# A change to a kernel

A Trainium2 kernel in raw Bass. Each change is traced through the code before it is run; then its result is given, and at the end why.

## The inputs

From the reference program:

~~~python
D_MODEL = 1024
BATCH = 1
SEQ = 512
DEPTH = 1
N_META = 16
ATT_HEADS = 4
ATT_HEAD_DIM = 64
ATT_V_DIM = 2 * ATT_HEAD_DIM
REC_HEADS = 4
REC_DK = 128
REC_DV = 128
ATT_WIDTH = ATT_HEADS * ATT_V_DIM
REC_WIDTH = REC_HEADS * REC_DV
MIX_WIDTH = ATT_WIDTH + REC_WIDTH
COL_SIZES = (
    ATT_HEADS * 2 * ATT_HEAD_DIM,
    ATT_HEADS * 2 * ATT_HEAD_DIM,
    ATT_WIDTH,
    REC_HEADS * REC_DK,
    REC_HEADS * REC_DK,
    REC_WIDTH,
    REC_WIDTH,
)
IN_COLS = sum(COL_SIZES)
SPLIT_POINTS = tuple(int(v) for v in np.cumsum(COL_SIZES)[:-1])
Q_BLOCK = 128
REC_CHUNK = 64
ROPE_THETA = 10000.0
PEER_HEADS = 8
PEER_QUERY_DIM = 256
N_KEYS = 128
N_EXPERTS = N_KEYS * N_KEYS
PEER_TOPK = 16
PEER_BLOCK = 128
EPS = 1e-6
CHUNK = 64
N_HEADS_SB = 8
HEAD_DIM_SB = 64
D_SB = N_HEADS_SB * HEAD_DIM_SB
N_GROUPS_SGU = 8
GROUP_DIM_SGU = 64
D_SGU = N_GROUPS_SGU * GROUP_DIM_SGU
SGU_CHUNK = 128
IN_WIDTHS = (D_SB, D_SB, D_SB, D_SB, D_SGU, D_SGU, D_SGU, D_MODEL, D_MODEL)
def setup_inputs(seed=0):
    out = dict(first_inputs(seed))
    for name, value in second_inputs(seed + 1).items():
        if name != "x":
            out[name + "_2"] = value
    return out
def setup_inputs(seed=0):
    import zlib
    import numpy as np
    out = dict(_drawn_inputs(seed))
    spreads = {}
    factors = {'rec_norm_w': 9.238,
     'diff_lambda_k2': 5.903,
     'diff_subln_w': 2.716,
     'sgu_ln_g_2': 3.324,
     'sgu_ln_b_2': 3.339,
     'b_spatial_2': 2.982,
     'diff_lambda_q1': 2.971,
     'ffn_norm_w': 3.597}
    for name, (base, spread) in spreads.items():
        noise = np.random.default_rng([zlib.crc32(name.encode()), seed]).standard_normal(out[name].shape)
        drawn = base * np.exp(spread * noise) if base else spread * noise
        out[name] = __import__('jax').numpy.asarray(drawn.astype(out[name].dtype))
    for name, factor in factors.items():
        out[name] = (out[name] * factor).astype(out[name].dtype)
    return out
~~~

## The kernel

This version passes the check below. Parts that the changes do not touch are left out, as marked.

~~~python
from contextlib import ExitStack
import numpy as np
import concourse.bass as bass
from concourse import mybir
ALU = mybir.AluOpType
ACT = mybir.ActivationFunctionType
AXX = mybir.AxisListType.X
F32 = mybir.dt.float32
U32 = mybir.dt.uint32
I32 = mybir.dt.int32
P = 128
D = 1024
KT = D // P
SEQ = 512
NB = SEQ // P
NM = 16
T = NM + SEQ
W = 512
HA, DH = 4, 64
HR = 4
LEVELS = 7
HP = 8
NK = 128
TOP = 16
SLOTS = HP * TOP
RING = 8
H2, DH2 = 8, 64
NG, GC = 8, 64
EPS = 1e-6
NEG = -1e30
FMIN = -3.4028234663852886e38
LAM0 = 0.2
RA = RB = 3
CHUNKS = ["ak", "av", "rf", "ri", "aq", "rq", "rg", "o0", "o1", "p0", "p1", "p2", "p3",
          "q2", "k2", "v2", "za", "ub", "vb", "zb", "ga0", "ga1", "gb0", "gb1", "up0", "up1", "w0", "w1"]
WIN_AT = {"aq": 0, "ak": 1, "av": 2, "rq": 3, "rf": 4, "ri": 5, "rg": 6}
WIN2_AT = {n: i for i, n in enumerate(["q2", "k2", "v2", "za", "ub", "vb", "zb", "ga0", "ga1", "gb0", "gb1"])}
JOBS_A = [("ak", 5), ("av", 5), ("rf", 5), ("ri", 5), ("aq", 4), ("rq", 4), ("rg", 4)]
JOBS_B = [("trA", 10), ("rotk", 5), ("rotq", 4)]
# ... lines 40 to 66 left out
def ends(jobs):
    at, out = 0, {}
    for name, n in jobs:
        at += n
        out[name] = at
    return out
A_END = ends(JOBS_A)
B_END = ends(JOBS_B)
class Arena:
    def __init__(self, tensor, at, end):
        self.tensor, self.at, self.end = tensor, at, end
    def take(self, n):
        ap = self.tensor[:, self.at:self.at + n]
        self.at += n
        assert self.at <= self.end, (self.at, self.end)
        return ap
def cut(ap, *dims):
    names = "abcd"[:len(dims)]
    return ap.rearrange(f"p ({' '.join(names)}) -> p {' '.join(names)}", **dict(zip(names, dims)))
def build(nc, t, out):
    ctx = ExitStack()
    with ctx:
        def sb(name, words, dt=F32):
            return ctx.enter_context(nc.sbuf_tensor(name, [P, words], dt))
        def sem(name):
            return ctx.enter_context(nc.semaphore(name))
        pa = [ctx.enter_context(nc.psum_tensor(f"pa{i}", [P, 512], F32)) for i in range(RA)]
        pb = [ctx.enter_context(nc.psum_tensor(f"pb{i}", [P, 512], F32)) for i in range(RB)]
        py = [ctx.enter_context(nc.psum_tensor(f"py{i}", [P, 512], F32)) for i in range(2)]
        ident = sb("ident", P)[:, :]
        h = cut(sb("h", NB * D)[:, :], NB, D)
        wbuf = cut(sb("wbuf", 2 * KT * W)[:, :], 2, KT, W)
        small = Arena(sb("small", 768), 0, 768)
        KB = 256
        area = sb("area", 39700)
# ... lines 102 to 148 left out
        AT = cut(p1.take(NB * W), NB, W)
        o_rec = cut(p1.take(NB * W), NB, W)
        S = p1.take(W)
# ... lines 152 to 160 left out
        wT = cut(p1.take(2 * 640), 2, 640)
        mixT = cut(area[:, word(_qr):word(_qr) + KT * SEQ], KT, SEQ)
        sq = S
        p2 = Arena(area, 0, 39700)
        xn = cut(p2.take(NB * D), NB, D)
        _xnt = p2.take(KT * SEQ)
        xnT = cut(_xnt, KT, SEQ)
        qp = cut(p2.take(4 * SEQ), 4, SEQ)
        skT = cut(p2.take(2 * HP * NK), 2 * HP, NK)
        tk = Arena(area, word(_xnt), word(_xnt) + 8192)
        sc = cut(p2.take(NB * 2 * HP * NK), NB, 2 * HP, NK)
        ur = cut(p2.take(RING * D), RING, D)
        vr_ = cut(p2.take(RING * D), RING, D)
        ffnw = p2.take(D)
        dg = cut(p2.take(RING * P), RING, P)
        hid = cut(tk.take(2 * SLOTS), 2, SLOTS)
        idxu = cut(tk.take(2 * SLOTS).bitcast(I32), 2, SLOTS)
        iru = cut(p2.take(2 * RING).bitcast(I32), 2, RING)
        irv = cut(p2.take(2 * RING).bitcast(I32), 2, RING)
        d8 = p2.take(RING)
        dots = tk.take(SLOTS)
        gate = cut(tk.take(2 * SLOTS), 2, SLOTS)
        sv = cut(tk.take(2 * HP * TOP), 2 * HP, TOP)
        si = cut(tk.take(2 * HP * TOP).bitcast(U32), 2 * HP, TOP)
        sif = cut(tk.take(2 * HP * TOP), 2 * HP, TOP)
        s2 = tk.take(NK)
        cand = cut(tk.take(HP * TOP * TOP), HP, TOP, TOP)
        c2 = tk.take(TOP * TOP)
        ts_ = cut(tk.take(HP * TOP), HP, TOP)
        pos = cut(tk.take(HP * TOP).bitcast(U32), HP, TOP)
        pi = cut(tk.take(HP * TOP).bitcast(U32), HP, TOP)
        pif = cut(tk.take(2 * HP * TOP), 2, HP * TOP)
        oh = tk.take(HP * TOP * TOP)
        e01 = cut(tk.take(2 * HP * TOP), 2, HP * TOP)
        gsum = tk.take(2 * HP)
        iota = small.take(TOP)
        finw1 = tk.take(D)
        zero = p2.take(P)
        p3 = Arena(area, 0, 39700)
        _ht = p3.take(KT * SEQ)
        hT = cut(_ht, KT, SEQ)
        o2 = cut(_ht[:, 0:NB * W], NB, W)
        _q2 = p3.take(2 * 4 * SEQ)
        q2T = cut(_q2[:, 0:2048], 4, SEQ)
        k2T = cut(_q2[:, 2048:4096], 4, SEQ)
        mT = cut(_q2, KT, SEQ)
        v2 = cut(p3.take(NB * W), NB, W)
# ... lines 208 to 237 left out
        a_full, a_free = sem("a_full"), sem("a_free")
        b_full, b_free = sem("b_full"), sem("b_free")
        act_s, dve_s = sem("act_s"), sem("dve_s")
        pool_s = sem("pool_s")
# ... lines 242 to 250 left out
        fv = sem("fv")
        u_free, v_free = sem("u_free"), sem("v_free")
        u_full = [sem(f"u_full{i}") for i in range(RING)]
        v_full = [sem(f"v_full{i}") for i in range(RING)]
        idx_ready, dots_ready, hid_ready = sem("idx_ready"), sem("dots_ready"), sem("hid_ready")
        gexp, gmax = sem("gexp"), sem("gmax")
        dg_ready = sem("dg_ready")
# ... lines 258 to 264 left out
        CP = 16 * 2
        CQ = 16 * 4
        @block.sync
        def _(sp):
# ... lines 269 to 275 left out
            for n, c in enumerate(CHUNKS):
                slot = wbuf[:, n % 2, :, :]
                if n >= 2:
                    last = CHUNKS[n - 2]
                    if last in A_END:
                        sp.wait_ge(a_full, A_END[last])
                    else:
                        sp.wait_ge(b_full, B_END[last])
# ... lines 284 to 301 left out
                if c == "p0":
                    sp.wait_ge(b_free, B_END["o1"])
                    sp.dma_start(skT, t["skT"]).then_inc(ld_p, 16)
                    sp.dma_start(ffnw, t["ffnw"].broadcast_to([P, D])).then_inc(ld_p, 16)
                if c == "k2":
                    sp.wait_ge(a_free, A_END["sc3"])
                    sp.dma_start(finw1, t["finw1"].broadcast_to([P, D])).then_inc(ld_p, 16)
                    sp.wait_ge(h1_done, 1)
                    sp.dma_start(lng, t["lng"].broadcast_to([P, W])).then_inc(ld_q, 16)
# ... lines 311 to 318 left out
        def _(pe):
            na, nb, nw, wl = [0], [0], [0], [0, 0]
            def a_bank():
                n = na[0]
                if n >= RA:
                    pe.wait_ge(a_free, n - RA + 1)
                na[0] += 1
                return pa[n % RA]
            def b_bank():
                n = nb[0]
                if n >= RB:
                    pe.wait_ge(b_free, n - RB + 1)
                nb[0] += 1
                return pb[n % RB]
            def chunk(n_dma=1):
                n = nw[0]
                wl[n % 2] += 16 * n_dma
                pe.wait_ge(w_in_sem[n % 2], wl[n % 2])
                nw[0] += 1
                return wbuf[:, n % 2, :, :]
            def at(name_a=None, name_b=None):
                if name_a:
                    assert na[0] == A_END[name_a], (name_a, na[0], A_END[name_a])
                if name_b:
                    assert nb[0] == B_END[name_b], (name_b, nb[0], B_END[name_b])
            def mm(o, l, r, start, stop):
                return nc.tensor.matmul(o, l, r, start=start, stop=stop, skip_group_check=True)
            def cols_real(w, src, lo, bank):
                for i in range(4):
                    ps = bank()
                    for k in range(KT):
                        last = mm(ps[:, 0:SEQ], w[:, k, P * i:P * (i + 1)], src[:, k, lo:lo + SEQ], k == 0, k == KT - 1)
                    last.then_inc(a_full, 1)
                return last
            def cols_meta(w):
                ps = a_bank()
                for i in range(4):
                    for k in range(KT):
                        last = mm(ps[:, NM * i:NM * (i + 1)], w[:, k, P * i:P * (i + 1)], aT[:, k, 0:NM],
                                  k == 0, k == KT - 1)
                last.then_inc(a_full, 1)
                return last
            def rows_real(w, src, lo):
                for b in range(NB):
                    ps = a_bank()
                    for k in range(KT):
                        last = mm(ps[:, :], src[:, k, lo + P * b:lo + P * (b + 1)], w[:, k, :], k == 0, k == KT - 1)
                    last.then_inc(a_full, 1)
            def rows_meta(w):
                ps = a_bank()
                for k in range(KT):
                    last = mm(ps[0:NM, :], aT[:, k, 0:NM], w[:, k, :], k == 0, k == KT - 1)
                last.then_inc(a_full, 1)
# ... lines 372 to 390 left out
            for i in range(HA):
                mm(b_bank()[:, 0:SEQ], rotm, raw[:, i, NM:T], True, True).then_inc(b_full, 1)
            ps = b_bank()
            for i in range(HA):
# ... lines 395 to 406 left out
            cols_real(w, aT, NM, a_bank)
            pe.wait_ge(a_free, A_END["aq"])
            for i in range(HA):
                mm(b_bank()[:, 0:SEQ], rotm, raw[:, i, NM:T], True, True).then_inc(b_full, 1)
            w = chunk()
            rows_real(w, aT, NM)
# ... lines 413 to 415 left out
            def scores(b, hh):
                lo = NM if b == NB - 1 else 0
                for part in range(2):
                    rows = slice(DH * part, DH * (part + 1))
                    mm(b_bank()[:, 0:NM + P * (b + 1) - lo], qT[rows, hh, P * b:P * (b + 1)],
                       kT[rows, hh, lo:NM + P * (b + 1)], True, True).then_inc(b_full, 1)
                for part in range(2 if lo else 0):
                    rows = slice(DH * part, DH * (part + 1))
                    mm(b_bank()[:, 0:NM], qT[rows, hh, P * b:P * (b + 1)], kT[rows, hh, 0:NM],
                       True, True).then_inc(b_full, 1)
            def sums(n, b, hh):
                pe.wait_ge(wt_ready, n + 1)
                ww = wts[:, n % 2, :]
                tiles = [ww[:, 0:P]] + [ww[:, NM + P * j:NM + P * (j + 1)] for j in range(b + 1)]
                for lo in range(0, len(tiles), 4):
# ... lines 431 to 433 left out
                    last.then_inc(a_full, 1)
                pe.wait_ge(a_free, A_END[f"wt{b}{hh}"])
                ps = a_bank()
                vcols = slice(P * hh, P * (hh + 1))
# ... lines 438 to 460 left out
            for b in [4] + list(range(NB)):
# ... lines 462 to 465 left out
                last.then_inc(a_full, 1)
            pe.wait_ge(a_free, A_END["kdt"])
            ps = b_bank()
            for hh in range(HR):
# ... lines 470 to 505 left out
            for b in range(NB):
                pe.wait_ge(xn_done, b + 1)
                for g in range(2):
# ... lines 509 to 512 left out
                    last.then_inc(a_full, 1)
            pe.wait_ge(a_free, A_END["xnt"])
            pe.wait_ge(ld_p, CP)
            for i in range(4):
                w = chunk()
                cols_real(w, xnT, 0, a_bank)
                pe.wait_ge(a_free, A_END[f"p{i}"])
                for b in range(NB):
                    ps = a_bank()
                    for j in range(4):
                        last = mm(ps[:, P * j:P * (j + 1)], qp[:, j, P * b:P * (b + 1)], skT[:, 4 * i + j, :], True, True)
                    last.then_inc(a_full, 1)
                at(f"sc{i}")
            for b in range(NB):
                if b:
                    pe.wait_ge(y_free, b)
                for c in range(2):
                    mm(py[c][:, :], ident, h[:, b, W * c:W * (c + 1)], True, False)
                with pe.Fori(0, SLOTS // RING) as it:
                    for s in range(RING):
                        if s % 4 == 0:
                            pe.wait_ge(dg_ready, it * 2 + (b * (SLOTS // 4) + s // 4 + 1))
                        pe.wait_ge(v_full[s], it * 16 + (b * (SLOTS // RING) * 16 + 16))
                        for c in range(2):
                            last = nc.tensor.matmul(py[c][:, :], dg[:, s, :], vr_[:, s, W * c:W * (c + 1)],
                                                    start=False, stop=False, skip_group_check=True)
                        last.then_inc(v_free, 1)
                for c in range(2):
                    last = mm(py[c][:, :], zero, h[:, b, W * c:W * (c + 1)], False, True)
                last.then_inc(y_full, 1)
            for b in range(NB):
                pe.wait_ge(rows_done, 5 + b + 1)
                for g in range(2):
                    ps = b_bank()
                    for k in range(4):
                        last = nc.tensor.transpose(ps[:, P * k:P * (k + 1)],
# ... lines 549 to 559 left out
            def scores2(b, hh):
                rows = slice(DH2 * (hh % 2), DH2 * (hh % 2 + 1))
                mm(b_bank()[:, 0:P * (b + 1)], q2T[rows, hh // 2, P * b:P * (b + 1)], k2T[rows, hh // 2, 0:P * (b + 1)],
                   True, True).then_inc(b_full, 1)
            scores2(*pairs2[0])
            for n, (b, hh) in enumerate(pairs2):
# ... lines 566 to 571 left out
                last.then_inc(a_full, 1)
                pe.wait_ge(a_free, A_END[f"w2{b}{hh}"])
                ps = a_bank()
                for j in range(b + 1):
# ... lines 576 to 593 left out
            at("yt")
            pe.wait_ge(a_free, A_END["yt"])
            for j in range(2):
                w = chunk(2)
# ... lines 598 to 613 left out
            at("mt")
            pe.wait_ge(a_free, A_END["mt"])
            for j in range(2):
                w = chunk()
# ... lines 618 to 624 left out
        def _(act):
            na, own = [0], [0]
            fn = nc.scalar.activation
            def bank():
                act.wait_ge(a_full, na[0] + 1)
                na[0] += 1
                return pa[(na[0] - 1) % RA]
            def step(ins):
                own[0] += 1
                ins.then_inc(act_s, 1)
                act.wait_ge(act_s, own[0])
            def empty(dst, func=ACT.Copy, cols=slice(0, 512), rows=slice(0, P), scale=1.0, view=None):
                ps = bank()[rows, cols]
                if view:
                    ps = view(ps)
                fn(dst, ps, func, scale=scale).then_inc(a_free, 1)
            act.wait_ge(ld_x, 32)
            act.wait_ge(dve_s, 1)
            for b in range(NB):
                fn(an[:, b, :], h[:, b, :], ACT.Square, accum_out=ss[:, b:b + 1])
# ... lines 645 to 695 left out
            for l in range(LEVELS):
# ... lines 697 to 699 left out
                fn(e3[:, :, half:], e3[:, :, half:], ACT.Exp)
                fn(e3[:, :, 0:half], e3[:, :, 0:half], ACT.Exp, scale=-1.0).then_inc(ex_done, 1)
            act.wait_ge(d_done, LEVELS + 1)
            fn(ex, ex, ACT.Exp)
# ... lines 704 to 717 left out
            act.wait_ge(ms_done, 4)
            fn(rt[:, 0:NB], ss[:, 0:NB], ACT.Sqrt).then_inc(rt_done, 1)
            for b in range(NB):
                for g in range(2):
                    empty(xnT[:, 4 * g:4 * g + 4, P * b:P * (b + 1)], view=lambda x: cut(x, 4, P))
            for i in range(4):
                for j in range(4):
                    empty(qp[:, j, :])
                for b in range(NB):
                    empty(sc[:, b, 4 * i:4 * i + 4, :], view=lambda x: cut(x, 4, P))
            for b in range(NB + 1):
                if b < NB:
                    act.wait_ge(gmax, b + 1)
                    fn(gate[:, b % 2, :], gate[:, b % 2, :], ACT.Exp).then_inc(gexp, 1)
                if b < NB:
                    act.wait_ge(dots_ready, b + 1)
                    fn(dots, dots, ACT.Gelu).then_inc(hid_ready, 1)
            act.wait_ge(y_free, NB)
            for b in range(NB):
                last = fn(xn[:, b, :], h[:, b, :], ACT.Square, accum_out=ss[:, b:b + 1])
            last.then_inc(sq_done, 1)
            act.wait_ge(ms_done, 5)
            fn(rt[:, 0:NB], ss[:, 0:NB], ACT.Sqrt).then_inc(rt_done, 1)
            act.wait_ge(h1_done, 1)
            for b in range(NB):
                last = fn(an2[:, b, :], h[:, b, :], ACT.Square, accum_out=ss[:, b:b + 1])
# ... lines 744 to 792 left out
        def _(dve):
            nb_, own = [0], [0]
            V = nc.vector
            def bank():
                dve.wait_ge(b_full, nb_[0] + 1)
                nb_[0] += 1
                return pb[(nb_[0] - 1) % RB]
            def emptied(ins):
                ins.then_inc(b_free, 1)
                dve.wait_ge(b_free, nb_[0])
            def step(ins):
                own[0] += 1
                ins.then_inc(dve_s, 1)
                dve.wait_ge(dve_s, own[0])
            def mean_root(k, n, count):
                V.tensor_scalar(ss[:, 0:n], ss[:, 0:n], 1.0 / count, EPS, ALU.mult, ALU.add).then_inc(ms_done, 1)
                dve.wait_ge(rt_done, k)
                V.reciprocal(rs[:, 0:n], rt[:, 0:n]).then_inc(rs_done, 1)
                dve.wait_ge(rs_done, k)
            def copy_level(l):
                for b in range(NB):
                    emptied(V.copy_predicated(cut(AT[:, b, :], HR, P),
                                              masks[:, l, :].bitcast(I32).unsqueeze(1).broadcast_to([P, HR, P]),
                                              cut(bank()[:, :], HR, P)))
# ... lines 817 to 825 left out
            step(V.reduce_sum(lamt[:, 0:1], lam_in[:, 0, :], AXX))
            V.reduce_sum(lamt[:, 1:2], lam_in[:, 2, :], AXX).then_inc(prm_d, 1)
            V.memset(kmt, 0.0)
            V.memset(S, 0.0)
# ... lines 830 to 837 left out
            for b in [4] + list(range(NB)):
                n = NM if b == 4 else P
                lo = 0 if b == 4 else NM + P * b
                for g in range(2):
                    ps = cut(bank()[:, :], 4, P)[:, :, 0:n]
                    emptied(V.tensor_tensor(aT[:, 4 * g:4 * g + 4, lo:lo + n], ps,
                                    normw[:, 4 * g:4 * g + 4].unsqueeze(2).broadcast_to([P, 4, n]), ALU.mult))
            dve.wait_ge(a_free, A_END["ak"])
            step(V.tensor_tensor(kT, raw, cosT.unsqueeze(1).broadcast_to([P, HA, T]), ALU.mult))
            for i in range(HA):
# ... lines 848 to 853 left out
            emptied(V.tensor_tensor(kT[:, :, 0:NM], kT[:, :, 0:NM], cut(St[:, 0:HA * NM], HA, NM), ALU.add))
            dve.wait_ge(a_free, A_END["rf"])
            for i in range(HR):
                for x in (_kr[:, SEQ * i:SEQ * (i + 1)], kmt[:, NM * i:NM * (i + 1)]):
# ... lines 858 to 870 left out
            step(last)
            dve.wait_ge(a_free, A_END["aq"])
            step(V.tensor_tensor(qT, raw[:, :, NM:T], cosT[:, NM:T].unsqueeze(1).broadcast_to([P, HA, SEQ]), ALU.mult))
            for i in range(HA):
# ... lines 875 to 878 left out
            for b in range(NB):
                nk = NM + P * (b + 1)
                dl = NM + P * b
                for hh in range(HA):
# ... lines 883 to 891 left out
                    step(V.tensor_reduce(mx[:, 0, :], es[:, :, 0:nk], AXX, ALU.max))
                    V.tensor_scalar(nm[:, 0, :], mx[:, 0, :], -(DH ** -0.5), None, ALU.mult).then_inc(mx_done, 1)
                    dve.wait_ge(e_done, n + 1)
                    step(V.reciprocal(rr[:, 0, :], rsum[:, 0, :]))
                    step(V.tensor_scalar(rr[:, 0, 1:2], rr[:, 0, 1:2], lam, -1.0, ALU.mult, ALU.mult))
                    if n >= 2:
                        dve.wait_ge(a_free, A_END[f"wt{(n - 2) // HA}{(n - 2) % HA}"])
                    step(V.tensor_scalar(es[:, 0, 0:nk], es[:, 0, 0:nk], rr[:, 0, 0:1], None, ALU.mult))
                    V.scalar_tensor_tensor(wts[:, n % 2, 0:nk], es[:, 1, 0:nk], rr[:, 0, 1:2], es[:, 0, 0:nk],
                                           ALU.mult, ALU.add).then_inc(wt_ready, 1)
                    n += 1
            for l in range(LEVELS):
# ... lines 904 to 917 left out
                V.tensor_tensor(x3[:, :, half:], e3[:, :, half:], q3[:, :, half:], ALU.mult)
                V.tensor_tensor(x3[:, :, 0:half], e3[:, :, 0:half], k3[:, :, 0:half], ALU.mult).then_inc(x_ready, 1)
            for l in (LEVELS - 1, LEVELS):
                copy_level(l)
# ... lines 922 to 925 left out
            V.tensor_tensor(ex.rearrange("p (n s) -> p n s", s=P), c3[:, :, P - 1:P].broadcast_to([P, HR * NB, P]), c3,
                            ALU.subtract).then_inc(d_done, 1)
            dve.wait_ge(ex_done, LEVELS + 1)
            V.tensor_tensor(_qr, _qr, x0, ALU.mult)
# ... lines 930 to 935 left out
            for b in range(NB - 1):
                ps = bank()
                dve.wait_ge(a_full, A_END[f"ro{b}"])
                elb = el[:, 0:16].rearrange("p (h b) -> p h b", b=NB)[:, :, b:b + 1].broadcast_to([P, HR, P])
                step(V.tensor_tensor(cut(S, HR, P), cut(S, HR, P), elb, ALU.mult))
# ... lines 941 to 943 left out
            for k, (rows, end) in enumerate(((o_att, "o33"), (o_rec, "ro3"))):
                dve.wait_ge(a_free, A_END[end])
                flat = (o_att, o_rec)[k].rearrange("p b n -> p (b n)")
                step(V.tensor_tensor(cum, flat, flat, ALU.mult))
# ... lines 948 to 964 left out
                for b in range(NB):
                    emptied(V.tensor_tensor(h[:, b, W * j:W * (j + 1)], h[:, b, W * j:W * (j + 1)], bank()[:, :], ALU.add))
            dve.wait_ge(sq_done, 2)
            mean_root(4, NB, D)
            dve.wait_ge(ld_p, CP)
            for b in range(NB):
                V.scalar_tensor_tensor(xn[:, b, :], h[:, b, :], rs[:, b:b + 1], ffnw, ALU.mult, ALU.mult)\
                    .then_inc(xn_done, 1)
            dve.wait_ge(xn_done, NB)
            dve.wait_ge(a_free, A_END["sc3"])
            def topk(b):
                for i in range(2 * HP):
                    row = sc[:, b, i, :]
                    step(V.max(sv[:, i, 0:8], row))
                    V.max_index(si[:, i, 0:8], sv[:, i, 0:8], row)
                    step(V.match_replace(s2, sv[:, i, 0:8], row, FMIN))
                    step(V.max(sv[:, i, 8:16], s2))
                    step(V.max_index(si[:, i, 8:16], sv[:, i, 8:16], s2))
                step(V.tensor_copy(sif, si))
                sv2 = sv.rearrange("p (h a) k -> p h a k", a=2)
                sf2 = sif.rearrange("p (h a) k -> p h a k", a=2)
                dims = [P, HP, TOP, TOP]
                step(V.tensor_tensor(cand, sv2[:, :, 0, :].unsqueeze(3).broadcast_to(dims),
                                     sv2[:, :, 1, :].unsqueeze(2).broadcast_to(dims), ALU.add))
                for i in range(HP):
                    row = cand[:, i, :, :].rearrange("p a b -> p (a b)")
                    step(V.max(ts_[:, i, 0:8], row))
                    V.max_index(pos[:, i, 0:8], ts_[:, i, 0:8], row)
                    step(V.match_replace(c2, ts_[:, i, 0:8], row, FMIN))
                    step(V.max(ts_[:, i, 8:16], c2))
                    step(V.max_index(pos[:, i, 8:16], ts_[:, i, 8:16], c2))
                g3 = cut(gate[:, b % 2, :], HP, TOP)
                V.tensor_tensor(g3, ts_, ts_[:, :, 0:1].broadcast_to([P, HP, TOP]), ALU.subtract).then_inc(gmax, 1)
                for a in range(2):
                    if a == 0:
                        step(V.tensor_scalar(pi, pos, 4, None, ALU.logical_shift_right))
                    else:
                        step(V.tensor_scalar(pi, pos, TOP - 1, None, ALU.bitwise_and))
                    step(V.tensor_copy(cut(pif[:, a, :], HP, TOP), pi))
                    o4 = cut(oh, HP, TOP, TOP)
                    step(V.tensor_tensor(cut(oh, SLOTS, TOP), pif[:, a, :].unsqueeze(2).broadcast_to([P, SLOTS, TOP]),
                                         iota.unsqueeze(1).broadcast_to([P, SLOTS, TOP]), ALU.is_equal))
                    step(V.tensor_tensor(o4, o4, sf2[:, :, a, :].unsqueeze(2).broadcast_to(dims), ALU.mult))
                    step(V.tensor_reduce(e01[:, a, :], cut(oh, SLOTS, TOP), AXX, ALU.add))
                V.scalar_tensor_tensor(idxu[:, b % 2, :], e01[:, 0, :], float(NK), e01[:, 1, :], ALU.mult, ALU.add)\
                    .then_inc(idx_ready, 1)
                dve.wait_ge(gexp, b + 1)
                step(V.tensor_reduce(gsum[:, 0:HP], g3, AXX, ALU.add))
                step(V.reciprocal(gsum[:, HP:2 * HP], gsum[:, 0:HP]))
                step(V.tensor_tensor(g3, g3, gsum[:, HP:2 * HP].unsqueeze(2).broadcast_to([P, HP, TOP]), ALU.mult))
            V.memset(zero, 0.0).then_inc(v_free, RING)
            V.memset(d8, 0.0).then_inc(u_free, RING)
            dve.wait_ge(u_free, RING)
            for stage in range(NB + 1):
                if stage < NB:
                    topk(stage)
                bb, bv = stage, stage - 1
                with dve.Fori(0, SLOTS // RING) as it:
                    if stage < NB:
                        for s in range(RING):
                            dve.wait_ge(u_full[s], it * 16 + (bb * (SLOTS // RING) * 16 + 16))
                            V.tensor_tensor_reduce(ur[:, s, :], ur[:, s, :], xn[:, bb, :], 1.0, 0.0, ALU.mult, ALU.add,
                                                   d8[:, s:s + 1]).then_inc(u_free, 1)
                        dve.wait_ge(u_free, it * RING + (RING + bb * SLOTS + RING))
                        V.tensor_copy(dots[:, bass.ds(it * RING, RING)], d8).then_inc(fv, 1)
                        dve.wait_ge(fv, it + (bb * (SLOTS // RING) + 1))
                    if stage:
                        for half in range(2):
                            dve.wait_ge(v_free, it * RING + (bv * SLOTS + 4 * half + 4))
                            V.tensor_tensor(dg[:, 4 * half:4 * half + 4, :], ident.unsqueeze(1).broadcast_to([P, 4, P]),
                                            hid[:, bv % 2, bass.ds(it * RING + 4 * half, 4)].unsqueeze(2)
                                            .broadcast_to([P, 4, P]), ALU.mult).then_inc(dg_ready, 1)
                if stage < NB:
                    dve.wait_ge(fv, (bb + 1) * (SLOTS // RING))
                    V.memset(d8, 0.0).then_inc(dots_ready, 1)
                    dve.wait_ge(hid_ready, bb + 1)
                    step(V.tensor_tensor(hid[:, bb % 2, :], dots, gate[:, bb % 2, :], ALU.mult))
                if stage:
                    dve.wait_ge(y_full, stage)
                    for c in range(2):
                        last = V.tensor_copy(h[:, bv, W * c:W * (c + 1)], py[c][:, :])
                    last.then_inc(y_free, 1)
            dve.wait_ge(sq_done, 3)
            mean_root(5, NB, D)
            dve.wait_ge(ld_p, CP + 16)
            for b in range(NB):
                last = V.scalar_tensor_tensor(h[:, b, :], h[:, b, :], rs[:, b:b + 1], finw1, ALU.mult, ALU.mult)
# ... lines 1052 to 1059 left out
            dve.wait_ge(ld_q, CQ)
            dve.wait_ge(a_free, A_END["vb"])
            vflat = vb.rearrange("p b n -> p (b n)")
            NGB = NB * NG
# ... lines 1064 to 1075 left out
            step(V.tensor_tensor(cut(vc, NB, W), cut(vc, NB, W), lng.unsqueeze(1).broadcast_to([P, NB, W]), ALU.mult))
            V.tensor_tensor(vb, cut(vc, NB, W), lnb.unsqueeze(1).broadcast_to([P, NB, W]), ALU.add).then_inc(ln_v, 1)
            step(V.memset(ones, 1.0))
            n = 0
            for b in range(NB):
                nk = P * (b + 1)
                for hh in range(H2):
# ... lines 1083 to 1093 left out
                    step(V.tensor_tensor_scan(rcs[:, 0:nk][:, ::-1], ones[:, 0:nk], rc[:, ::-1], 0.0, ALU.mult, ALU.add))
                    V.tensor_tensor(z[:, 0:nk], z[:, 0:nk], rcs[:, 0:nk], ALU.subtract).then_inc(wl_ready, 1)
                    n += 1
            dve.wait_ge(a_free, A_END["o237"])
            for b in range(NB):
                ps = bank()
# ... lines 1100 to 1121 left out
        def _(pool):
            steps = 0
            for stage in range(NB + 1):
                bu, bv = stage, stage - 1
                if stage < NB:
                    pool.wait_ge(idx_ready, stage + 1)
                per = (stage < NB) + (stage > 0)
                with pool.Fori(0, SLOTS // (2 * RING)) as it:
                    for turn in range(2):
                        at = it * (2 * RING) + turn * RING
                        if stage < NB:
                            nc.gpsimd.tensor_copy(iru[:, turn, :], idxu[:, bu % 2, bass.ds(at, RING)]).then_inc(pool_s, 1)
                        if stage:
                            nc.gpsimd.tensor_copy(irv[:, turn, :], idxu[:, bv % 2, bass.ds(at, RING)]).then_inc(pool_s, 1)
                        pool.wait_ge(pool_s, it * (2 * per) + (steps + per * (turn + 1)))
                        nc.gpsimd.nop(nofuse=True)
                        for s in range(RING):
                            if stage < NB:
                                pool.wait_ge(u_free, it * (2 * RING) + (bu * SLOTS + turn * RING + s + 1))
                                nc.gpsimd.nop(nofuse=True)
                                nc.gpsimd.indirect_dma_start(ur[:, s, :], None, t["peer_u"], bass.IndirectOffsetOnAxis(
                                    ap=iru[:, turn, s:s + 1].bitcast(U32), axis=0)).then_inc(u_full[s], 16)
                            if stage:
                                pool.wait_ge(v_free, it * (2 * RING) + (bv * SLOTS + turn * RING + s + 1))
                                nc.gpsimd.nop(nofuse=True)
                                nc.gpsimd.indirect_dma_start(vr_[:, s, :], None, t["peer_v"], bass.IndirectOffsetOnAxis(
                                    ap=irv[:, turn, s:s + 1].bitcast(U32), axis=0)).then_inc(v_full[s], 16)
                steps += (SLOTS // RING) * per
def word(ap):
    return ap.offset
def shape_constants():
# ... lines 1153 to 1158 left out
    half = DH // 2
# ... lines 1160 to 1177 left out
def kernel(**inputs):
# ... lines 1179 to 1202 left out
    for name, a in arrays.items():
        a = c(a)
        feed[f"in_{name}"] = a
        t[name] = nc.dram_tensor(f"in_{name}", a.shape, mybir.dt.from_np(a.dtype), kind="ExternalInput").ap()
    out = nc.dram_tensor("out_0", (SEQ, D), F32, kind="ExternalOutput").ap()
# ... lines 1208 to 1211 left out
~~~

## The check

Each version is built for the chip and then run in the instruction-level simulator with its race detector on. The run must end, and the outputs must be finite and agree with the reference within bounds. A version can fail by a data race, a semaphore race, a deadlock, NaN or inf, wrong values, a read of memory that it has not written, or a refusal by the build. The simulator fills memory that was never written with NaN and refuses most reads of bytes that still belong to an earlier tile.

## Change 1, to the kernel above

~~~diff
--- before.py
+++ after.py
@@ -18,12 +18,14 @@
 W = 512
 HA, DH = 4, 64
 HR = 4
+HEAD_STEPS = 24
 LEVELS = 7
 HP = 8
 NK = 128
 TOP = 16
 SLOTS = HP * TOP
 RING = 8
+ROUNDS = SLOTS // RING
 H2, DH2 = 8, 64
 NG, GC = 8, 64
 EPS = 1e-6
@@ -167,35 +169,36 @@
         xnT = cut(_xnt, KT, SEQ)
         qp = cut(p2.take(4 * SEQ), 4, SEQ)
         skT = cut(p2.take(2 * HP * NK), 2 * HP, NK)
-        tk = Arena(area, word(_xnt), word(_xnt) + 8192)
-        sc = cut(p2.take(NB * 2 * HP * NK), NB, 2 * HP, NK)
+        sc = cut(p2.take(NB * 2 * HP * NK), NB, 2 * HP * NK)
         ur = cut(p2.take(RING * D), RING, D)
         vr_ = cut(p2.take(RING * D), RING, D)
-        ffnw = p2.take(D)
-        dg = cut(p2.take(RING * P), RING, P)
-        hid = cut(tk.take(2 * SLOTS), 2, SLOTS)
-        idxu = cut(tk.take(2 * SLOTS).bitcast(I32), 2, SLOTS)
+        _ffn = p2.take(D)
+        ffnw = _ffn
+        dg = cut(_xnt[:, 0:2 * RING * P], 2, RING, P)
+        finw1 = _xnt[:, 2 * RING * P:2 * RING * P + D]
+        hid = cut(p2.take(2 * SLOTS), 2, SLOTS)
+        idxu = cut(p2.take(3 * SLOTS).bitcast(I32), 3, SLOTS)
+        gate = cut(p2.take(2 * SLOTS), 2, SLOTS)
+        dots = p2.take(SLOTS)
         iru = cut(p2.take(2 * RING).bitcast(I32), 2, RING)
         irv = cut(p2.take(2 * RING).bitcast(I32), 2, RING)
         d8 = p2.take(RING)
-        dots = tk.take(SLOTS)
-        gate = cut(tk.take(2 * SLOTS), 2, SLOTS)
-        sv = cut(tk.take(2 * HP * TOP), 2 * HP, TOP)
-        si = cut(tk.take(2 * HP * TOP).bitcast(U32), 2 * HP, TOP)
-        sif = cut(tk.take(2 * HP * TOP), 2 * HP, TOP)
+        gsum = p2.take(2 * HP)
+        zero = p2.take(P)
+        iota = small.take(TOP)
+        tk = Arena(area, word(_ffn), word(_ffn) + D)
+        rows2 = cut(tk.take(2 * NK), 2, NK)
         s2 = tk.take(NK)
-        cand = cut(tk.take(HP * TOP * TOP), HP, TOP, TOP)
-        c2 = tk.take(TOP * TOP)
-        ts_ = cut(tk.take(HP * TOP), HP, TOP)
-        pos = cut(tk.take(HP * TOP).bitcast(U32), HP, TOP)
-        pi = cut(tk.take(HP * TOP).bitcast(U32), HP, TOP)
-        pif = cut(tk.take(2 * HP * TOP), 2, HP * TOP)
-        oh = tk.take(HP * TOP * TOP)
-        e01 = cut(tk.take(2 * HP * TOP), 2, HP * TOP)
-        gsum = tk.take(2 * HP)
-        iota = small.take(TOP)
-        finw1 = tk.take(D)
-        zero = p2.take(P)
+        sv = cut(tk.take(2 * TOP), 2, TOP)
+        si = cut(tk.take(2 * TOP).bitcast(U32), 2, TOP)
+        sif = cut(tk.take(2 * TOP), 2, TOP)
+        cand = tk.take(TOP * TOP)
+        top_s = tk.take(TOP)
+        pos = tk.take(TOP).bitcast(U32)
+        pi = tk.take(TOP).bitcast(U32)
+        e01 = cut(tk.take(2 * TOP), 2, TOP)
+        c2 = rows2.rearrange("p a k -> p (a k)")
+        oh = cut(c2, TOP, TOP)
         p3 = Arena(area, 0, 39700)
         _ht = p3.take(KT * SEQ)
         hT = cut(_ht, KT, SEQ)
@@ -528,15 +531,15 @@
                     pe.wait_ge(y_free, b)
                 for c in range(2):
                     mm(py[c][:, :], ident, h[:, b, W * c:W * (c + 1)], True, False)
-                with pe.Fori(0, SLOTS // RING) as it:
-                    for s in range(RING):
-                        if s % 4 == 0:
-                            pe.wait_ge(dg_ready, it * 2 + (b * (SLOTS // 4) + s // 4 + 1))
-                        pe.wait_ge(v_full[s], it * 16 + (b * (SLOTS // RING) * 16 + 16))
-                        for c in range(2):
-                            last = nc.tensor.matmul(py[c][:, :], dg[:, s, :], vr_[:, s, W * c:W * (c + 1)],
-                                                    start=False, stop=False, skip_group_check=True)
-                        last.then_inc(v_free, 1)
+                with pe.Fori(0, ROUNDS // 2) as it:
+                    for turn in range(2):
+                        pe.wait_ge(dg_ready, it * 2 + (b * ROUNDS + turn + 1))
+                        for s in range(RING):
+                            pe.wait_ge(v_full[s], it * 32 + (b * ROUNDS * 16 + 16 * turn + 16))
+                            for c in range(2):
+                                last = nc.tensor.matmul(py[c][:, :], dg[:, turn, s, :], vr_[:, s, W * c:W * (c + 1)],
+                                                        start=False, stop=False, skip_group_check=True)
+                            last.then_inc(v_free, 1)
                 for c in range(2):
                     last = mm(py[c][:, :], zero, h[:, b, W * c:W * (c + 1)], False, True)
                 last.then_inc(y_full, 1)
@@ -724,14 +727,14 @@
                 for j in range(4):
                     empty(qp[:, j, :])
                 for b in range(NB):
-                    empty(sc[:, b, 4 * i:4 * i + 4, :], view=lambda x: cut(x, 4, P))
+                    empty(sc[:, b, W * i:W * (i + 1)])
             for b in range(NB + 1):
+                if b:
+                    act.wait_ge(dots_ready, b)
+                    fn(dots, dots, ACT.Gelu).then_inc(hid_ready, 1)
                 if b < NB:
                     act.wait_ge(gmax, b + 1)
                     fn(gate[:, b % 2, :], gate[:, b % 2, :], ACT.Exp).then_inc(gexp, 1)
-                if b < NB:
-                    act.wait_ge(dots_ready, b + 1)
-                    fn(dots, dots, ACT.Gelu).then_inc(hid_ready, 1)
             act.wait_ge(y_free, NB)
             for b in range(NB):
                 last = fn(xn[:, b, :], h[:, b, :], ACT.Square, accum_out=ss[:, b:b + 1])
@@ -800,10 +803,14 @@
             def emptied(ins):
                 ins.then_inc(b_free, 1)
                 dve.wait_ge(b_free, nb_[0])
-            def step(ins):
+            def step(ins, it=None):
                 own[0] += 1
                 ins.then_inc(dve_s, 1)
-                dve.wait_ge(dve_s, own[0])
+                if it is None:
+                    dve.wait_ge(dve_s, own[0])
+                else:
+                    dve.wait_ge(dve_s, it * HEAD_STEPS + own[0])
+                    V.nop(nofuse=True)
             def mean_root(k, n, count):
                 V.tensor_scalar(ss[:, 0:n], ss[:, 0:n], 1.0 / count, EPS, ALU.mult, ALU.add).then_inc(ms_done, 1)
                 dve.wait_ge(rt_done, k)
@@ -971,74 +978,93 @@
                 V.scalar_tensor_tensor(xn[:, b, :], h[:, b, :], rs[:, b:b + 1], ffnw, ALU.mult, ALU.mult)\
                     .then_inc(xn_done, 1)
             dve.wait_ge(xn_done, NB)
-            dve.wait_ge(a_free, A_END["sc3"])
-            def topk(b):
-                for i in range(2 * HP):
-                    row = sc[:, b, i, :]
-                    step(V.max(sv[:, i, 0:8], row))
-                    V.max_index(si[:, i, 0:8], sv[:, i, 0:8], row)
-                    step(V.match_replace(s2, sv[:, i, 0:8], row, FMIN))
-                    step(V.max(sv[:, i, 8:16], s2))
-                    step(V.max_index(si[:, i, 8:16], sv[:, i, 8:16], s2))
-                step(V.tensor_copy(sif, si))
-                sv2 = sv.rearrange("p (h a) k -> p h a k", a=2)
-                sf2 = sif.rearrange("p (h a) k -> p h a k", a=2)
-                dims = [P, HP, TOP, TOP]
-                step(V.tensor_tensor(cand, sv2[:, :, 0, :].unsqueeze(3).broadcast_to(dims),
-                                     sv2[:, :, 1, :].unsqueeze(2).broadcast_to(dims), ALU.add))
-                for i in range(HP):
-                    row = cand[:, i, :, :].rearrange("p a b -> p (a b)")
-                    step(V.max(ts_[:, i, 0:8], row))
-                    V.max_index(pos[:, i, 0:8], ts_[:, i, 0:8], row)
-                    step(V.match_replace(c2, ts_[:, i, 0:8], row, FMIN))
-                    step(V.max(ts_[:, i, 8:16], c2))
-                    step(V.max_index(pos[:, i, 8:16], ts_[:, i, 8:16], c2))
-                g3 = cut(gate[:, b % 2, :], HP, TOP)
-                V.tensor_tensor(g3, ts_, ts_[:, :, 0:1].broadcast_to([P, HP, TOP]), ALU.subtract).then_inc(gmax, 1)
+            def best_keys(b, it, first, a):
+                if a == 0:
+                    step(V.tensor_copy(rows2.rearrange("p a k -> p (a k)"),
+                                       sc[:, b, bass.ds(it * (2 * NK) + first * 2 * NK, 2 * NK)]), it)
+                step(V.max(sv[:, a, 0:8], rows2[:, a, :]), it)
+                V.max_index(si[:, a, 0:8], sv[:, a, 0:8], rows2[:, a, :])
+                step(V.match_replace(s2, sv[:, a, 0:8], rows2[:, a, :], FMIN), it)
+                step(V.max(sv[:, a, 8:16], s2), it)
+                step(V.max_index(si[:, a, 8:16], sv[:, a, 8:16], s2), it)
+            def best_sums(b, it, first):
+                V.tensor_copy(sif, si)
+                step(V.tensor_tensor(cut(cand, TOP, TOP), sv[:, 0, :].unsqueeze(2).broadcast_to([P, TOP, TOP]),
+                                     sv[:, 1, :].unsqueeze(1).broadcast_to([P, TOP, TOP]), ALU.add), it)
+                step(V.max(top_s[:, 0:8], cand), it)
+                V.max_index(pos[:, 0:8], top_s[:, 0:8], cand)
+                step(V.match_replace(c2, top_s[:, 0:8], cand, FMIN), it)
+                step(V.max(top_s[:, 8:16], c2), it)
+                step(V.max_index(pos[:, 8:16], top_s[:, 8:16], c2), it)
+                step(V.tensor_scalar(gate[:, b % 2, bass.ds(it * TOP + first * TOP, TOP)], top_s, top_s[:, 0:1], None,
+                                     ALU.subtract), it)
+            def experts(b, it, first):
                 for a in range(2):
                     if a == 0:
-                        step(V.tensor_scalar(pi, pos, 4, None, ALU.logical_shift_right))
+                        step(V.tensor_scalar(pi, pos, 4, None, ALU.logical_shift_right), it)
                     else:
-                        step(V.tensor_scalar(pi, pos, TOP - 1, None, ALU.bitwise_and))
-                    step(V.tensor_copy(cut(pif[:, a, :], HP, TOP), pi))
-                    o4 = cut(oh, HP, TOP, TOP)
-                    step(V.tensor_tensor(cut(oh, SLOTS, TOP), pif[:, a, :].unsqueeze(2).broadcast_to([P, SLOTS, TOP]),
-                                         iota.unsqueeze(1).broadcast_to([P, SLOTS, TOP]), ALU.is_equal))
-                    step(V.tensor_tensor(o4, o4, sf2[:, :, a, :].unsqueeze(2).broadcast_to(dims), ALU.mult))
-                    step(V.tensor_reduce(e01[:, a, :], cut(oh, SLOTS, TOP), AXX, ALU.add))
-                V.scalar_tensor_tensor(idxu[:, b % 2, :], e01[:, 0, :], float(NK), e01[:, 1, :], ALU.mult, ALU.add)\
-                    .then_inc(idx_ready, 1)
+                        step(V.tensor_scalar(pi, pos, TOP - 1, None, ALU.bitwise_and), it)
+                    step(V.tensor_tensor(oh, pi.unsqueeze(2).broadcast_to([P, TOP, TOP]),
+                                         iota.unsqueeze(1).broadcast_to([P, TOP, TOP]), ALU.is_equal), it)
+                    step(V.tensor_tensor(oh, oh, sif[:, a, :].unsqueeze(1).broadcast_to([P, TOP, TOP]), ALU.mult), it)
+                    step(V.tensor_reduce(e01[:, a, :], oh, AXX, ALU.add), it)
+                step(V.scalar_tensor_tensor(idxu[:, b % 3, bass.ds(it * TOP + first * TOP, TOP)], e01[:, 0, :],
+                                            float(NK), e01[:, 1, :], ALU.mult, ALU.add), it)
+            def gates(b):
+                V.tensor_copy(gsum[:, 0:1], gate[:, b % 2, 0:1]).then_inc(gmax, 1)
                 dve.wait_ge(gexp, b + 1)
+                g3 = cut(gate[:, b % 2, :], HP, TOP)
                 step(V.tensor_reduce(gsum[:, 0:HP], g3, AXX, ALU.add))
                 step(V.reciprocal(gsum[:, HP:2 * HP], gsum[:, 0:HP]))
                 step(V.tensor_tensor(g3, g3, gsum[:, HP:2 * HP].unsqueeze(2).broadcast_to([P, HP, TOP]), ALU.mult))
+            for i in range(4):
+                dve.wait_ge(a_free, A_END[f"sc{i}"])
+                base = own[0]
+                with dve.Fori(0, 2) as it:
+                    best_keys(0, it, 2 * i, 0)
+                    best_keys(0, it, 2 * i, 1)
+                    best_sums(0, it, 2 * i)
+                    experts(0, it, 2 * i)
+                assert own[0] - base == HEAD_STEPS, own[0] - base
+                own[0] += HEAD_STEPS
+            V.tensor_copy(gsum[:, 0:1], gate[:, 0, 0:1]).then_inc(idx_ready, 1)
+            gates(0)
             V.memset(zero, 0.0).then_inc(v_free, RING)
             V.memset(d8, 0.0).then_inc(u_free, RING)
             dve.wait_ge(u_free, RING)
             for stage in range(NB + 1):
-                if stage < NB:
-                    topk(stage)
                 bb, bv = stage, stage - 1
-                with dve.Fori(0, SLOTS // RING) as it:
-                    if stage < NB:
-                        for s in range(RING):
-                            dve.wait_ge(u_full[s], it * 16 + (bb * (SLOTS // RING) * 16 + 16))
+                with dve.Fori(0, ROUNDS // 2) as it:
+                    for turn in range(2):
+                        if stage:
+                            dve.wait_ge(v_free, it * (2 * RING) + (bv * SLOTS + turn * RING))
+                            V.tensor_tensor(dg[:, turn, :, :], ident.unsqueeze(1).broadcast_to([P, RING, P]),
+                                            hid[:, bv % 2, bass.ds(it * (2 * RING) + turn * RING, RING)].unsqueeze(2)
+                                            .broadcast_to([P, RING, P]), ALU.mult).then_inc(dg_ready, 1)
+                        for s in range(RING if stage < NB else 0):
+                            dve.wait_ge(u_full[s], it * 32 + (bb * ROUNDS * 16 + 16 * turn + 16))
                             V.tensor_tensor_reduce(ur[:, s, :], ur[:, s, :], xn[:, bb, :], 1.0, 0.0, ALU.mult, ALU.add,
                                                    d8[:, s:s + 1]).then_inc(u_free, 1)
-                        dve.wait_ge(u_free, it * RING + (RING + bb * SLOTS + RING))
-                        V.tensor_copy(dots[:, bass.ds(it * RING, RING)], d8).then_inc(fv, 1)
-                        dve.wait_ge(fv, it + (bb * (SLOTS // RING) + 1))
-                    if stage:
-                        for half in range(2):
-                            dve.wait_ge(v_free, it * RING + (bv * SLOTS + 4 * half + 4))
-                            V.tensor_tensor(dg[:, 4 * half:4 * half + 4, :], ident.unsqueeze(1).broadcast_to([P, 4, P]),
-                                            hid[:, bv % 2, bass.ds(it * RING + 4 * half, 4)].unsqueeze(2)
-                                            .broadcast_to([P, 4, P]), ALU.mult).then_inc(dg_ready, 1)
+                            if stage < NB - 1 and s % 4 == 3:
+                                if turn == 0:
+                                    best_keys(bb + 1, it, 0, s // 4)
+                                elif s == 3:
+                                    best_sums(bb + 1, it, 0)
+                                else:
+                                    experts(bb + 1, it, 0)
+                        if stage < NB:
+                            dve.wait_ge(u_free, it * (2 * RING) + (RING + bb * SLOTS + (turn + 1) * RING))
+                            V.tensor_copy(dots[:, bass.ds(it * (2 * RING) + turn * RING, RING)], d8).then_inc(fv, 1)
+                            dve.wait_ge(fv, it * 2 + (bb * ROUNDS + turn + 1))
+                if stage < NB - 1:
+                    own[0] += HEAD_STEPS * (ROUNDS // 2 - 1)
+                    V.tensor_copy(gsum[:, 0:1], gate[:, (bb + 1) % 2, 0:1]).then_inc(idx_ready, 1)
                 if stage < NB:
-                    dve.wait_ge(fv, (bb + 1) * (SLOTS // RING))
                     V.memset(d8, 0.0).then_inc(dots_ready, 1)
                     dve.wait_ge(hid_ready, bb + 1)
                     step(V.tensor_tensor(hid[:, bb % 2, :], dots, gate[:, bb % 2, :], ALU.mult))
+                if stage < NB - 1:
+                    gates(bb + 1)
                 if stage:
                     dve.wait_ge(y_full, stage)
                     for c in range(2):
@@ -1130,9 +1156,9 @@
                     for turn in range(2):
                         at = it * (2 * RING) + turn * RING
                         if stage < NB:
-                            nc.gpsimd.tensor_copy(iru[:, turn, :], idxu[:, bu % 2, bass.ds(at, RING)]).then_inc(pool_s, 1)
+                            nc.gpsimd.tensor_copy(iru[:, turn, :], idxu[:, bu % 3, bass.ds(at, RING)]).then_inc(pool_s, 1)
                         if stage:
-                            nc.gpsimd.tensor_copy(irv[:, turn, :], idxu[:, bv % 2, bass.ds(at, RING)]).then_inc(pool_s, 1)
+                            nc.gpsimd.tensor_copy(irv[:, turn, :], idxu[:, bv % 3, bass.ds(at, RING)]).then_inc(pool_s, 1)
                         pool.wait_ge(pool_s, it * (2 * per) + (steps + per * (turn + 1)))
                         nc.gpsimd.nop(nofuse=True)
                         for s in range(RING):
~~~

### Trace

1. Hunks.
- Constants: `HEAD_STEPS = 24`, `ROUNDS = 16`.
- Layout: `sc` flat; `dg` (2×8×128) and `finw1` move onto `xnT`; `hid`, `idxu` (3 slots), `gate`, `dots`, `gsum` move into p2; per-head top-k scratch lies over `ffnw`; `c2` and `oh` alias `rows2`.
- PE: 8 trips of 2 turns, one `dg_ready` wait per round, `dg[:, turn, s, :]`.
- ACT: flat `sc` copy; Gelu of block b-1 still precedes Exp of block b.
- `step`: loop form `it * HEAD_STEPS + own[0]`, plus a nop.
- DVE: top-k per head; block 0 in four `Fori(0, 2)`, block bb+1 inside stage bb; dummy copies into `gsum[:, 0:1]` carry `idx_ready` and `gmax`; waits on `dg`, `u_full`, `u_free`, `fv` rewritten; the post-loop `fv` wait removed.
- Pool: `idxu` slot `% 3`.

2. Space. p2 words: 4096+4096+2048+2048+8192+8192+8192+1024 = 37888; plus 256+384+256+128+16+16+8+16+128 = 1208; total 39096 ≤ 39700. `area` is unchanged. tk: 256+128+96+256+48+32 = 816 ≤ 1024.

3. Step counts. `best_keys` a=0: 5, a=1: 4, `best_sums` 6, `experts` 2×4+1 = 9; sum 24, so the assert holds. Block 0: trip 0 waits base+1..base+24, trip 1 base+25..base+48, then `own += 24` gives base+48. Stage loop: turn 0 s=3, s=7, turn 1 s=3, s=7 trace 24 steps; trip 7 ends at base+168+24 = 192, and `own += 24*7` matches. In stage 3 and 4 no steps are traced and nothing is added.

4. Scratch over `ffnw`: is it overwritten while still read? `dve.wait_ge(xn_done, NB)` follows the four readers and precedes the first `rows2` write. The DMA into `ffnw` was met by `ld_p >= CP`. Closed.

5. `sc` reads. `a_free >= A_END["sc{i}"]` covers columns 512i..512i+511; heads 2i, 2i+1 read 256·(2i+it), last 1792..2047. By stage 0 `sc3` has been waited for, covering all blocks.

6. `dg` and `finw1` over `xnT`. PE reads of `xnT` in p3 precede the ACT copies counted in `sc3`; DVE waits `sc3` before any `dg` write, SP waits `A_END["sc3"]` before the `finw1` DMA. Words 0..2047 and 2048..3071 do not overlap.

7. Inside one head. The unstepped `max_index(si[:, a, 0:8], …)` reads `sv` and `rows2`, both stepped earlier. Its output is consumed by `tensor_copy(sif, si)` after later steps on the same queue; the Trainium skill (PSUM — Partial Sum Buffer) states the VectorE queue is strict FIFO and that an increment attached to an engine instruction fires on its completion. `match_replace(c2, …)` overwrites `rows2` after both `best_keys` calls are stepped, and the next head's copy into `rows2` follows the last step of `experts`. `oh` is written after `max_index(pos[:, 8:16], …, c2)` is stepped. `pi` as uint32 input to `is_equal` holds 0..15, exact after conversion to fp32; `top_s[:, 0:1]` is an fp32 pointer scalar in SBUF. Expert index: e01[0]·128+e01[1], as before.

8. `dg` ring: can DVE overwrite `dg[turn]` while PE reads it? `v_free` starts at 8, so after PE finishes n slots it is 8+n. Global round r = 16·bv+2·it+turn waits `v_free >= 8r`, so n ≥ 8(r-1): rounds through r-2 are done, and r-2 is the previous user of that half. r=0: wait 0; r=2: 16, round 0 done; r=63: 504, round 61 done. PE waits `dg_ready >= r+1` and `v_full[s] >= 16(r+1)`; last 64 and 1024. Each `v_full[s]` has one gather in flight, since Pool waits `v_free >= 8r+s+1`. At r=0, 1 the wait value 8 is met by the `zero` memset.

9. `d8` and `dots`. Round r waits `u_free >= 8+8(r+1)`, copies, then waits `fv >= r+1`. The final in-loop wait (it=7, turn=1) is 16·bb+16, equal to the removed one, so the memset of `d8` is still ordered. `dots` is rewritten in stage bb+1 after the stepped `hid` product.

10. Deadlock? Pool stage s waits `idx_ready >= s+1`, raised after stage s-1's loop. Pool gathers u and v alternately; v of round r needs PE round r-1, needing `dg` r-1, issued by DVE at the start of its matching turn after PE round r-3. No cycle. ACT order: Exp 0, Gelu 0, Exp 1; DVE order: `gmax` 1, `dots_ready` 1, wait `hid_ready` 1, `gmax` 2. They agree through Gelu 3.

11. `idxu` slots. Stage s writes slot (s+1)%3 while Pool reads s%3 and (s-1)%3: distinct. Stage 2 rewrites slot 0, last read by Pool's stage-1 `irv` copies; the first write (it=0, turn 1, s=7) follows `u_full` waits on stage-2 gathers, issued after Pool's `pool_s` waits of stage 1. `gate[(bb+1)%2]` was last read by the stepped `hid` product of stage bb-1.

12. The two dummy copies after block 0:
`V.tensor_copy(gsum[:, 0:1], gate[:, 0, 0:1]).then_inc(idx_ready, 1)`
`gates(0)` → `V.tensor_copy(gsum[:, 0:1], gate[:, b % 2, 0:1]).then_inc(gmax, 1)`
They are adjacent on DVE, both write the word `gsum[:, 0:1]`, and no wait lies between. DVE never waits on `idx_ready`; only Pool does. Is the second write ordered after the first completes? The Trainium skill (VectorE: DVE Perf Modes) says that an instruction that is not held may start before earlier Vector instructions finish, and that the pipeline drain is no visibility fence. Both copies start in quadrant 0 of SBUF with no pointer scalar, so the second is not held. The two writes carry the same value, and the word is replaced by the reduce after `gexp >= 1`, so numbers do not depend on the order. The pair is still two writes of the same bytes with no semaphore between them, on every schedule. That page measures read-after-write; for same-engine write-after-write it gives only the not-held rule. The printed passing code has no such back-to-back pair on one word.

13. Later pairs. In stage bb the `idx_ready` copy is followed by the `d8` memset, `hid_ready` (reached through `dots_ready`, raised by a later DVE instruction) and a step before `gates(bb+1)`, so these are ordered. The `idx_ready` copy reads `gate` before ACT's in-place Exp; ACT waits `gmax`, raised by the later DVE copy.

14. New instruction forms. `V.nop(nofuse=True)` and register-offset outputs in SBUF are 4-byte and element-aligned. The stage loops hold many more register-valued waits and slices; the Trainium skill does not say how many registers a loop may use, so no refusal follows from printed lines. The lines of `kernel` and `sums` are left out and untouched.

15. Weighing. Space, counts, rings and cross-engine orders close. One access pair stays open: the back-to-back writes to `gsum[:, 0:1]` before `gates(0)`'s wait, met on every run right after block 0's top-k. It is harmless to values, so a pass remains possible if queue order counts for two writes, and a register refusal is a smaller possibility. The forecast is a data race on `gsum[:, 0:1]`.

Verdict before the run: it fails with a data race (chance of passing: 40 in 100).

### Result

The version failed with a data race.

~~~text
RaceCondition: Single-core race (core 0)
WRITE(area) without proper synchronization with prior op WRITE(area) which is DVE instruction #576, but this WRITE is only synchronized with DVE instructions through #575.
Prior Instruction I-5140 : DVE TensorCopy out=[dt.float32@area_set+38952:[[39700, 128], [1, 1]]] in=[dt.float32@area_set+38528:[[39700, 128], [1, 1]]]  update:S[idx_ready]++1
Current Instruction I-5141 : DVE TensorCopy out=[dt.float32@area_set+38952:[[39700, 128], [1, 1]]] in=[dt.float32@area_set+38528:[[39700, 128], [1, 1]]]  update:S[gmax]++1
~~~

## Trying a fix

Step 12 found this fault: I-5140 (`idx_ready`) and I-5141 (`gmax`) both write word 38952, `gsum[:, 0:1]`, and the latter is synchronized only through #575, not #576. A repair must make DVE wait for `idx_ready` before `gates(0)`.

~~~diff
--- before.py
+++ after.py
@@ -1029,4 +1029,5 @@
                 own[0] += HEAD_STEPS
             V.tensor_copy(gsum[:, 0:1], gate[:, 0, 0:1]).then_inc(idx_ready, 1)
+            dve.wait_ge(idx_ready, 1)
             gates(0)
             V.memset(zero, 0.0).then_inc(v_free, RING)
~~~

The added wait covers I-5140 before I-5141 writes the word. The next `idx_ready` increment comes after that wait on DVE, so the count is unambiguous, and the wait depends on DVE alone, so it cannot deadlock. The later dummy copies already have waits between them. The space total and `HEAD_STEPS` stay unchanged. What remains is a fault in the stage loops, which the stopped run had not reached; their ring orders close on the printed lines, so a pass is likely. Chance of passing: 84 in 100.

The patched version passed the check.

The pass confirms that one DVE wait between the two copies is enough for the checker, and that the stage loops after it hold no fault that the check finds; the patched version was not run on a chip. The patch cures the fault by adding the missing order. The try's sentence that a repair must make DVE wait for `idx_ready` was too strong: a separate destination word for one of the two copies would also have removed the overlapping writes. It gives up the overlap of those two copies, once, after block 0. The printed stage loops show no second such pair.

## Why change 1 failed

The deciding rule comes from the message: a DVE write must be synchronized with an earlier write of the same bytes, by DVE too. The Trainium skill (VectorE: DVE Perf Modes) agrees that an unheld instruction can start early. Before the change `gmax` rose on the instruction that writes `g3` and `idx_ready` on the one that writes `idxu`, so their outputs never met.

No wrong value existed to cure: both copies read the same `gate` word, and the reduce after `gexp` overwrites `gsum[:, 0:1]` before any read (chip not run).

The trace in hindsight. Step 12 decided it. Step 10 holds: `dg` of round r-1 waits `v_free >= 8(r-1)`, which is PE through round r-3, and its ACT and DVE orders are those of the code; the counts of steps 2, 8 and 9 and the 24 head steps of step 3 recompute. Two sentences are loose without changing a conclusion: in step 3, stage 3 traces no head steps but still steps the `hid` product, and in step 8 only r=1 waits for 8, since r=0 waits for 0. The result settles step 15's doubt: queue order does not count for two DVE writes in the checker. The register doubt of step 14, a guess about the builder, is settled too, since the failing version was built and ran as far as the race, and the patched version ran to its end. Step 5 leaned on left-out `A_END` entries for `sc{i}`.

To carry over. When a dummy instruction is added only to carry a semaphore increment, check its destination against the neighbouring writes on the same engine: two DVE writes of the same bytes need a wait that orders them, direct or through another engine, or an explicit drain between them, or separate words, even with equal values.
